# A change to a kernel

A Trainium2 kernel in raw Bass. Each change is traced through the code before it is run; then its result is given, and at the end why.

## The inputs

From the reference program:

~~~python
D_MODEL = 1024
BATCH = 1
SEQ = 1024
DEPTH = 2
CHUNK = 64
Q_BLOCK = 128
HEAD_DIM = 64
EPS = 1e-5
NEG = -1e30
A_HEADS = 4
A_V_DIM = 2 * HEAD_DIM
B_HEADS = 4
B_KV_HEADS = 2
B_GROUP = B_HEADS // B_KV_HEADS
B_WINDOW = 128
B_WIN_CHUNKS = B_WINDOW // CHUNK
C_HEADS = 4
N_ALIBI = A_HEADS + B_HEADS
D_MIX = A_HEADS * A_V_DIM + B_HEADS * HEAD_DIM + C_HEADS * HEAD_DIM
D_FF = 4 * D_MODEL
SPLIT_SIZES = (
    A_HEADS * 2 * HEAD_DIM,
    A_HEADS * 2 * HEAD_DIM,
    A_HEADS * A_V_DIM,
    B_HEADS * HEAD_DIM,
    B_KV_HEADS * HEAD_DIM,
    B_KV_HEADS * HEAD_DIM,
    C_HEADS * HEAD_DIM,
    C_HEADS * HEAD_DIM,
    C_HEADS * HEAD_DIM,
    C_HEADS,
)
D_IN = sum(SPLIT_SIZES)
kernel_name = "hybrid_diff_swa_sink_fox_block"
_drawn_inputs = setup_inputs
def setup_inputs(seed: int = 0) -> dict:
    key = jax.random.key(seed)
    ks = jax.random.split(key, 13)
    nrm = jax.random.normal
    f32 = jnp.float32
    x = nrm(ks[0], (BATCH, SEQ, D_MODEL), f32)
    w_in = nrm(ks[1], (DEPTH, D_MODEL, D_IN), f32) * D_MODEL ** -0.5
    a_lambda = 0.1 * nrm(ks[2], (DEPTH, 4, HEAD_DIM), f32)
    a_subln = 1.0 + 0.02 * nrm(ks[3], (DEPTH, A_V_DIM), f32)
    b_sinks = 0.5 * nrm(ks[4], (DEPTH, B_HEADS), f32)
    c_fbias = 3.0 + 0.5 * nrm(ks[5], (DEPTH, C_HEADS), f32)
    w_out = nrm(ks[6], (DEPTH, D_MIX, D_MODEL), f32) * D_MIX ** -0.5
    g_mix = 1.0 + 0.02 * nrm(ks[7], (DEPTH, D_MODEL), f32)
    g_mlp = 1.0 + 0.02 * nrm(ks[8], (DEPTH, D_MODEL), f32)
    w_up = nrm(ks[9], (DEPTH, D_MODEL, D_FF), f32) * D_MODEL ** -0.5
    w_down = nrm(ks[10], (DEPTH, D_FF, D_MODEL), f32) * D_FF ** -0.5
    g_final = 1.0 + 0.02 * nrm(ks[11], (D_MODEL,), f32)
    return {"x": x, "w_in": w_in, "a_lambda": a_lambda, "a_subln": a_subln, "b_sinks": b_sinks,
            "c_fbias": c_fbias, "w_out": w_out, "g_mix": g_mix, "g_mlp": g_mlp,
            "w_up": w_up, "w_down": w_down, "g_final": g_final}
def setup_inputs(seed=0):
    import zlib
    import numpy as np
    out = dict(_drawn_inputs(seed))
    spreads = {}
    factors = {'a_subln': 4.618, 'b_sinks': 37.517, 'g_final': 23.147, 'c_fbias': 22.976, 'g_mlp': 4.792}
    for name, (base, spread) in spreads.items():
        noise = np.random.default_rng([zlib.crc32(name.encode()), seed]).standard_normal(out[name].shape)
        drawn = base * np.exp(spread * noise) if base else spread * noise
        out[name] = __import__('jax').numpy.asarray(drawn.astype(out[name].dtype))
    for name, factor in factors.items():
        out[name] = (out[name] * factor).astype(out[name].dtype)
    return out
~~~

## The kernel

This version passes the check below. Parts that the changes do not touch are left out, as marked.

~~~python
import math
from contextlib import ExitStack
import numpy as np
import concourse.bass as bass
from concourse import mybir
F32 = mybir.dt.float32
F32R = mybir.dt.float32r
ALU = mybir.AluOpType
ACT = mybir.ActivationFunctionType
AX = mybir.AxisListType
P = 128
BANK = 512
KB = 1024
class Half:
    def __init__(self, index, step, units, slab=None, side=0):
        self.index, self.step, self.units, self.slab, self.side = index, step, units, slab, side
# ... lines 17 to 22 left out
        self.step, self.first, self.half = step, first, half
        self.values = None
        self.pieces, self.ends, self.ended, self.split = [], None, None, []
        self.turns_v = None
# ... lines 27 to 30 left out
def hybrid_encoder(nc, x, w_in, a_lambda, a_subln, b_sinks, c_fbias, w_out, g_mix, g_mlp,
                   w_up, w_down, g_final, out):
    _, S, D = x.shape
    DEPTH = w_in.shape[0]
    HD = a_lambda.shape[2]
    AH, BH, CH = 4, b_sinks.shape[1], c_fbias.shape[1]
# ... lines 37 to 40 left out
    NC = D // P
    NQ = S // P
    GROUPS = F // D
# ... lines 44 to 46 left out
    OFF_BQ = OFF_AV + AH * 2 * HD
# ... lines 48 to 57 left out
    PAIRS = len(ORDER)
    FIRST_A = 4
    SLOPE_A = [2.0 ** (-8.0 * (2 * h + 1) / (AH + BH)) for h in range(AH)]
    SLOPE_B = [2.0 ** (-8.0 * (2 * h + 2) / (AH + BH)) for h in range(BH)]
    SLOPES = [(SLOPE_B[n], SLOPE_B[2 + n]) if g == "B" else (1.0, 1.0) if g == "C" else (SLOPE_A[n],) * 2
              for g, n in ORDER]
    Q, K, V_ = 0, 1, 2
    SLABS = [None, (0, Q), (0, K), (0, V_), (1, Q), (2, K), (2, Q), (2, V_)]
    for p in range(3, PAIRS):
        SLABS += [(p, Q), (p, K), (p, V_)]
    IN = len(SLABS)
# ... lines 69 to 71 left out
    NPARTIAL = 4
# ... lines 73 to 76 left out
    EVACS = IN + NPARTIAL + 8 + GROUPS * 2 * NC
# ... lines 78 to 84 left out
    def kv_slot(p):
        return 0 if ORDER[p][0] == "B" else (p + 1) % 2
# ... lines 87 to 102 left out
    halves, slots = [], []
    def add_half(step, units, slab=None, side=0):
# ... lines 105 to 181 left out
    for t in range(NT):
        now = [s for s in slots if s.step == t and (s.half is None or s.half.slab is None)]
        wide = phases(t) == 2
        for j in range(2):
            at = (j + 2 if len(now) >= 4 else j) if wide else 0
# ... lines 187 to 195 left out
    with ExitStack() as ctx:
        def sem(name):
            return ctx.enter_context(nc.semaphore(name))
# ... lines 199 to 201 left out
        W_AT, REGION_AT, PT_AT = 0, (20 * KB, 84 * KB), 148 * KB
        TMP_AT, RMS_AT, GATE_AT, X_AT, T_AT = 156 * KB, 160 * KB, 164 * KB, 168 * KB, 200 * KB
        w_raw = place("w_raw", [P, NC, P], W_AT)
        w_hi = place("w_hi", [P, 2, NC, P], W_AT + 4 * KB, F32R)
        w_lo = place("w_lo", [P, 2, NC, P], W_AT + 12 * KB, F32R)
# ... lines 207 to 223 left out
        lam_raw = place("lam_raw", [P, DEPTH * 4 * HD], PT_AT + 4 * KB)
        lam_prod_place = place("lam_prod", [P, DEPTH * 2 * HD], PT_AT + 6 * KB)
        sq_sum = place("sq_sum", [P, S], TMP_AT)
        part = place("part", [P, S], TMP_AT)
# ... lines 228 to 231 left out
        o_out = place("o_out", [P, PAIRS, S], X_AT)
        xt = place("xt", [P, NC, S], X_AT)
# ... lines 234 to 246 left out
        NPAR = (2 * DEPTH + 1) * NC
        param = small("param", [P, 64])
        mix_gain = small("mix_gain", [P, DEPTH * NC])
# ... lines 250 to 252 left out
        sink_raw = small("sink_raw", [P, DEPTH * BH])
        sink = small("sink", [P, DEPTH * 4])
        neg_lam = small("neg_lam", [P, DEPTH])
        lam_dot = small("lam_dot", [P, DEPTH * 2])
# ... lines 257 to 268 left out
        o_inv = small("o_inv", [P, AH * NQ])
# ... lines 270 to 272 left out
        ps = [ctx.enter_context(nc.psum_tensor(f"ps{i}", [P, 2 * BANK], F32)) for i in range(4)]
        w_loaded = sem("w_loaded")
        w_hi_done = sem("w_hi_done")
        w_split = sem("w_split")
        slab_done = sem("slab_done")
        last_done = sem("last_done")
        evacuated = sem("evacuated")
# ... lines 280 to 284 left out
        h_hi_done = sem("h_hi_done")
# ... lines 286 to 296 left out
        v_turned = sem("v_turned")
# ... lines 298 to 319 left out
        o_scaled = sem("o_scaled")
        y_ready = sem("y_ready")
        y_turned = sem("y_turned")
        setup_pool = sem("setup_pool")
        setup_dve = sem("setup_dve")
        setup_act = sem("setup_act")
        setup_pe = sem("setup_pe")
        par_loaded = sem("par_loaded")
        bc_loaded = sem("bc_loaded")
# ... lines 329 to 339 left out
        def _(sp):
# ... lines 341 to 343 left out
            sp.wait_ge(setup_pool, 1)
# ... lines 345 to 350 left out
            sp.dma_start(par_raw[NPAR:NPAR + DEPTH, :], a_subln).then_inc(par_loaded, 16)
            sp.dma_start(par_raw[NPAR + DEPTH:NPAR + 2 * DEPTH, F_ROW:P], c_fbias).then_inc(par_loaded, 16)
            def load(l, n, parts):
                if LOADS * l or not isinstance(n, int) or n:
                    sp.wait_ge(w_split, LOADS * l + n)
# ... lines 356 to 360 left out
            for l in range(DEPTH):
                win = w_dram(w_in, l)
                def load_proj(s):
# ... lines 364 to 367 left out
                    if grp == "B" and kind == Q:
                        at = OFF_BQ + HD * n
# ... lines 370 to 375 left out
                if l == 0:
                    for c in range(2, NC, 2):
                        load_x(c)
                    sp.dma_start(lam_raw[:], a_lambda.rearrange("(o l) k d -> o (l k d)", o=1).to_broadcast([P, DEPTH * 4 * HD])).then_inc(bc_loaded, 16)
                    sp.dma_start(sink_raw[:], b_sinks.rearrange("(o l) h -> o (l h)", o=1).to_broadcast([P, DEPTH * BH])).then_inc(bc_loaded, 16)
# ... lines 381 to 388 left out
                def restore(c):
                    sp.wait_ge(turned, NHALF * l + mix_ready[c])
                    sp.dma_start(xt[:, c], x_saved[:, c]).then_inc(x_back[c], 16)
# ... lines 392 to 397 left out
                load(l, EXTRA, [(w_raw[:, NPARTIAL * i:NPARTIAL * (i + 1)].rearrange("p a n -> p (a n)"),
# ... lines 399 to 420 left out
        def _(pool):
            pool.memset(par_raw[:], 0.0).then_inc(setup_pool, 1)
            pool.memset(ident_raw[:], 0.0).then_inc(setup_pool, 1)
            pool.memset(causal_raw[:], 0.0).then_inc(setup_pool, 1)
            pool.iota(far[:], [[-1, S]], base=S - P, channel_multiplier=1,
                      allow_small_or_imprecise_dtypes=True).then_inc(setup_pool, 1)
            pool.iota(near[:], [[-1, 2 * P]], base=P, channel_multiplier=1,
                      allow_small_or_imprecise_dtypes=True).then_inc(setup_pool, 1)
            pool.wait_ge(setup_pool, 5)
            pool.affine_select(out=ident_raw[:], in_=ident_raw[:], compare_op=ALU.not_equal, fill=1.0, base=0,
                               pattern=[[-1, P]], channel_multiplier=1).then_inc(setup_pool, 1)
            pool.affine_select(out=causal_raw[:], in_=causal_raw[:], compare_op=ALU.is_ge, fill=NEG, base=0,
                               pattern=[[-1, P]], channel_multiplier=1).then_inc(setup_pool, 1)
            def norm_squares(n):
                for k in range(NC):
                    pool.wait_ge(squared, NC * n + k + 1)
                    if k == 0:
                        if n:
                            pool.wait_ge(ss_done, n)
                        nc.gpsimd.tensor_tensor(sq_sum[:], ring[0][:], ones[:, 0:1].to_broadcast([P, S]),
                                                ALU.mult).then_inc(sq_added, 1)
                    else:
                        pool.wait_ge(sq_added, NC * n + k)
                        nc.gpsimd.tensor_tensor(sq_sum[:], sq_sum[:], ring[k % 2][:], ALU.add).then_inc(sq_added, 1)
            for l in range(DEPTH):
# ... lines 446 to 457 stand in the diff
                scale_head(1)
                for n in range(OUT, OUT + 3):
                    low_weights(n)
                scale_head(2)
                low_weights(OUT + 3)
                pool.wait_ge(w_hi_done, LOADS * l + EXTRA + 1)
                nc.gpsimd.tensor_tensor(xw_lo[:].rearrange("p i k n -> p (i k) n"), w_raw[:, 0:2 * NPARTIAL],
                                        xw_hi[:].rearrange("p i k n -> p (i k) n").bitcast(F32),
                                        ALU.subtract).then_inc(w_split, 1)
# ... lines 467 to 471 left out
        def _(act):
            A = nc.scalar
            def split_load(l, n):
                act.wait_ge(w_loaded, 32 * LOADS * l + 32 * n + 32)
                if n == EXTRA:
                    A.activation(xw_hi[:].rearrange("p i k n -> p (i k) n"), w_raw[:, 0:2 * NPARTIAL],
                                 ACT.Copy).then_inc(w_hi_done, 1)
                    return
                d = load_done(n)
                if DONE * l + d > 1:
# ... lines 482 to 493 stand in the diff
                act.wait_ge(ss_done, n + 1)
                A.activation(rms_col[:], ps[2][:, 0:NQ], ACT.Sqrt, bias=eps[:, 0:1], scale=1.0 / D).then_inc(rms_done, 1)
            def rms_to_rows(n):
                act.wait_ge(rms_spread, n + 1)
                A.activation(inv_rms[:], ps[2][:], ACT.Copy).then_inc(rms_out, 1)
            for c in range(1, NC, 2):
# ... lines 500 to 505 left out
            for c in range(NC):
                act.wait_ge(x_ready, c + 1)
                A.activation(wide_hi[0][:, c], xt[:, c], ACT.Copy, scale=param[:, c:c + 1]).then_inc(h_hi_done, 1)
# ... lines 509 to 514 left out
            act.drain()
            A.activation(rms_col[:], row_sq[:], ACT.Sqrt, bias=eps[:, 0:1], scale=1.0 / D).then_inc(rms_done, 1)
            for l in range(DEPTH):
                here, there = l % 2, (l + 1) % 2
                q_hi, k_hi, v_parts, probs = q_his[there], k_his[there], v_partss[there], probss[there]
                def part_high(s):
# ... lines 521 to 527 stand in the diff
                    dst = q_hi[:, q_slot(p)] if kind == Q else k_hi[:, kv_slot(p)]
                    A.activation(dst, part[:], ACT.Copy).then_inc(part_hi, 1)
                if l:
                    root_mean_square(2 * l - 1)
                split_load(l, 2)
                rms_to_rows(2 * l)
# ... lines 534 to 545 stand in the diff
                split_load(l, 5)
                act.wait_ge(x_spilled, 16 * NC * (l + 1))
# ... lines 548 to 556 stand in the diff
                    width, at = window(t)[1] * P, (2 * t + j) % 8
                    act.wait_ge(max_done, NT * l + t + 1)
                    total = a_sum[:, n * NQ + i:n * NQ + i + 1] if grp == "A" and j == 0 else row_sum[:, at:at + 1]
                    sl = slope[:, 2 * p + j:2 * p + j + 1]
                    e = A.activation(probs[:, (2 * t + j) % 4, 0:width], probs[:, (2 * t + j) % 4, 0:width], ACT.Exp,
                                     bias=neg_max[:, at:at + 1], scale=sl, accum_out=total)
                    if grp == "B":
                        e = A.activation(sink_exp[:, at:at + 1], sink[:, 4 * l + 2 * p + j:4 * l + 2 * p + j + 1], ACT.Exp,
                                         bias=neg_max[:, at:at + 1], scale=sl)
                    e.then_inc(exp_done, 1)
                def half_high(half):
                    act.wait_ge(turned, NHALF * l + half.index + 1)
                    bank = bank_of(l, half)
                    src = ps[2][:, BANK * bank:BANK * bank + half.blocks * P]
                    if half.slab is not None:
                        c = chunk_of(half.slab)
                        A.activation(wide_hi[here][:, half.slab, at_slab(half)], src, ACT.Copy,
                                     scale=mix_gain[:, NC * l + c:NC * l + c + 1]).then_inc(pt_hi_done, 1)
# ... lines 575 to 577 left out
                    A.activation(pt_hi[:, bank, 0:half.blocks], src.rearrange("p (b q) -> p b q", q=P),
                                 ACT.Copy).then_inc(pt_hi_done, 1)
                def finish_o(t):
# ... lines 581 to 583 left out
                    if grp == "A":
                        if NQ * (AH * l + n) + i:
                            act.wait_ge(o_squared, NQ * (AH * l + n) + i)
                        A.activation(o_junk[:], o_out[:, p, i * P:(i + 1) * P], ACT.Square,
                                     accum_out=o_sq[:, n * NQ + i:n * NQ + i + 1]).then_inc(o_squared, 1)
                        return
                    act.wait_ge(inv_ready, NQ * FIRST_A * l + t + 1)
                    for j in range(2):
                        at = i * P + (HD * n if grp == "B" else HD * j)
                        o = o_out[:, j if grp == "B" else p, at:at + HD]
                        e = A.activation(o, o, ACT.Copy, scale=inv_sum[:, (2 * t + j) % 8:(2 * t + j) % 8 + 1])
                    e.then_inc(o_normed, 1)
                def rms_of_heads(n0, n1):
                    act.wait_ge(o_var, 3 * l + (1 if n0 == 0 else n0))
                    A.activation(o_inv[:, n0 * NQ:n1 * NQ], o_inv[:, n0 * NQ:n1 * NQ], ACT.Sqrt).then_inc(o_rms, 1)
                for s in slots:
                    if s.ended is not None and s.ended < IN:
                        part_high(s.ended)
                    ahead = s.half and s.half.slab is None and s.step > FIRST_A * NQ and s.step % NQ >= 4
                    if ahead:
                        half_high(s.half)
                    for j in s.exps:
                        exponentials(s.step, j)
                    if s.stored is not None:
                        finish_o(s.stored)
                    if s.half and not ahead:
# ... lines 610 to 615 stand in the diff
                    finish_o(slots[-1].summed)
                finish_o(NT - 1)
                rms_of_heads(3, 4)
                for half in MIX_LAST:
                    half_high(half)
                h_hi = wide_hi[there]
                for f, c in enumerate(OFIN):
                    act.wait_ge(evacuated, EVACS * l + IN + NPARTIAL + f + 1)
                    prepare(2 * l, f, c, h_hi, 2 * NC * l + NC + c)
# ... lines 625 to 629 left out
                def next_weights(k, j):
                    act.wait_ge(w_loaded, 32 * (LOADS * l + FFN_LOAD + 2) + 32 * k + 32)
                    act.wait_ge(slab_done, DONE * l + FFN_DONE + 1 + k)
                    A.activation(w_hi[:, w_slot(l, FFN_DONE + j)], w_raw[:], ACT.Copy).then_inc(w_hi_done, 1)
                def hidden(g, m, j):
                    act.wait_ge(evacuated, EVACS * l + FFN_EVAC + 16 * g + 2 * m + (j + 1))
                    A.activation(ring[j][:], ring[j][:], ACT.Square)
                    act.drain()
                    A.activation(u_hi[:, 2 * m + j], ring[j][:], ACT.Copy).then_inc(relu_sq, 1)
# ... lines 639 to 651 left out
                for k in range(NC):
                    act.wait_ge(evacuated, EVACS * l + FFN_EVAC + 16 * (GROUPS - 1) + NC + k + 1)
                    if l + 1 < DEPTH:
                        prepare(2 * l + 1, k, k, wide_hi[there], 2 * NC * (l + 1) + k)
                        spill(k)
                    elif k:
                        act.wait_ge(sq_added, NC * (2 * l + 1) + k - 1)
                        A.activation(ring[k % 2][:], xt[:, k], ACT.Square).then_inc(squared, 1)
                    else:
                        act.wait_ge(sq_added, NC * (2 * l + 1) - 1)
                        A.activation(ring[k % 2][:], xt[:, k], ACT.Square).then_inc(squared, 1)
# ... lines 663 to 666 left out
            for c in range(NC):
# ... lines 668 to 671 left out
                A.activation(turn_in[c % 2][:], xt[:, c], ACT.Copy,
                             scale=param[:, 2 * DEPTH * NC + c:2 * DEPTH * NC + c + 1]).then_inc(y_ready, 1)
        @block.vector
        def _(dve):
# ... lines 676 to 678 left out
            for q, (s_lo, s_hi) in enumerate(SLOPES):
                for j, s in enumerate((s_lo, s_hi)):
                    V.memset(slope[:, 2 * q + j:2 * q + j + 1], s)
                    V.memset(neg_slope[:, 2 * q + j:2 * q + j + 1], -s)
                    V.memset(q_scale[j * HD:(j + 1) * HD, q:q + 1], HD ** -0.5 / s)
            V.memset(mix_gain[:], 1.0)
            dve.wait_ge(setup_pool, 5)
            for t in (far, near):
                V.scalar_tensor_tensor(out=t[:], in0=t[:], scalar=-1.0, in1=t[:], op0=ALU.mult, op1=ALU.min)
            V.drain()
# ... lines 689 to 693 left out
            V.tensor_copy(param[:], ps[1][:, 0:64])
            dve.wait_ge(setup_pool, 7)
            V.tensor_copy(ident_r[:], ident_raw[:])
            V.tensor_copy(causal[:], causal_raw[:])
            V.drain()
            def split_load(l, n):
                dve.wait_ge(w_hi_done, LOADS * l + n + 1)
                j = w_slot(l, load_done(n))
                V.tensor_tensor(w_lo[:, j], w_raw[:], w_hi[:, j].bitcast(F32), ALU.subtract).then_inc(w_split, 1)
            def h_low(count, hi, lo, c, gain):
                dve.wait_ge(h_hi_done, count)
                V.scalar_tensor_tensor(out=lo[:, c], in0=xt[:, c], scalar=param[:, gain:gain + 1],
                                       in1=hi[:, c].bitcast(F32), op0=ALU.mult, op1=ALU.subtract).then_inc(h_split, 1)
            def invert_rms(n):
                dve.wait_ge(rms_done, n + 1)
                V.reciprocal(rms_col[:], rms_col[:]).then_inc(rms_inverted, 1)
            for c in range(NC):
                dve.wait_ge(x_turned, c + 1)
                V.tensor_copy(xt[:, c], ps[2 + c % 2][:]).then_inc(x_ready, 1)
                if c:
                    h_low(c, wide_hi[0], wide_lo[0], c - 1, c - 1)
                if c in (1, 4):
                    split_load(0, c // 4)
            h_low(NC, wide_hi[0], wide_lo[0], NC - 1, NC - 1)
            for l in range(DEPTH):
                here, there = l % 2, (l + 1) % 2
                q_hi, q_lo, k_hi, k_lo = q_his[there], q_los[there], k_his[there], k_los[there]
                v_parts, probs = v_partss[there], probss[there]
                def evacuate(s):
                    dve.wait_ge(slab_done, DONE * l + s + 1)
                    if s > 1:
                        dve.wait_ge(split_done, NSPLIT * l + s - 1)
                    p, kind = SLABS[s]
                    src = ps[s % 2 if s < 4 else 1]
                    if kind == Q:
                        e = V.scalar_tensor_tensor(out=part[:], in0=src[:], scalar=q_scale[:, p:p + 1], in1=inv_rms[:],
                                                   op0=ALU.mult, op1=ALU.mult)
                    else:
                        e = V.tensor_tensor(part[:], src[:], inv_rms[:], ALU.mult)
                    e.then_inc(evacuated, 1)
                def part_low(s):
# ... lines 735 to 741 stand in the diff
                    else:
                        e = V.tensor_tensor(k_lo[:, kv_slot(p)], part[:], k_hi[:, kv_slot(p)].bitcast(F32), ALU.subtract)
                    e.then_inc(split_done, 1)
                invert_rms(2 * l)
# ... lines 746 to 751 stand in the diff
                V.drain()
                V.tensor_tensor(g_tmp, g_tmp, g_in, ALU.subtract)
# ... lines 754 to 766 stand in the diff
                    V.tensor_tensor(lam_prod, lam4[:, :, 0], lam4[:, :, 1], ALU.mult)
# ... lines 768 to 785 stand in the diff
                        lam_init = 0.8 - 0.6 * math.exp(-0.3 * n)
                        V.tensor_tensor(neg_lam[:, n:n + 1], lam_dot[:, 2 * n + 1:2 * n + 2], lam_dot[:, 2 * n:2 * n + 1],
                                        ALU.subtract)
                        V.drain()
                        V.tensor_scalar(neg_lam[:, n:n + 1], neg_lam[:, n:n + 1], -lam_init, None, ALU.add)
                    V.drain()
                def biased_max(t, ph):
# ... lines 793 to 798 left out
                    before = [h.index + 1 for h in halves if h.step is not None and h.step <= t - 2]
# ... lines 800 to 806 left out
                    for j in range(2):
# ... lines 808 to 811 left out
                        else:
                            bias = o_out[:, FIRST_A + 2 * n + j, key0:key1]
                        e = V.tensor_tensor_reduce(out=probs[:, (2 * t + j) % 4, key0:key1],
                                                   in0=ps[0][:, BANK * j:BANK * j + key1 - key0], in1=bias, scale=1.0,
                                                   scalar=row_max[:, a + j:a + j + 1] if ph else -3e38,
                                                   op0=ALU.add, op1=ALU.max, accum_out=to[:, a + j:a + j + 1])
# ... lines 818 to 820 left out
                    V.drain()
                    neg = neg_slope[:, 2 * p:2 * p + 1]
                    if grp == "B":
                        for j in range(2):
                            at = 4 * l + 2 * p + j
                            e = V.tensor_scalar(neg_max[:, a + j:a + j + 1], row_max[:, a + j:a + j + 1], sink[:, at:at + 1],
                                                neg_slope[:, 2 * p + j:2 * p + j + 1], ALU.max, ALU.mult)
                    else:
                        e = V.tensor_scalar(neg_max[:, a:a + 2], to[:, a:a + 2], neg, None, ALU.mult)
                    e.then_inc(max_done, 1)
                def combine(t):
# ... lines 832 to 836 left out
                    V.drain()
                    V.tensor_scalar(lam_ratio[:, c:c + 1], inv_sum[:, c + 1:c + 2], a_sum[:, n * NQ + i:n * NQ + i + 1],
                                    neg_lam[:, l:l + 1], ALU.mult, ALU.mult)
                    V.drain()
                    V.scalar_tensor_tensor(out=probs[:, (2 * t) % 4, 0:width], in0=probs[:, (2 * t + 1) % 4, 0:width],
                                           scalar=lam_ratio[:, c:c + 1], in1=probs[:, (2 * t) % 4, 0:width],
                                           op0=ALU.mult, op1=ALU.add).then_inc(combined, 1)
                def invert_sums(t):
                    c = (2 * t) % 8
                    dve.wait_ge(exp_done, 2 * NT * l + 2 * t + 2)
                    if ORDER[t // NQ][0] == "B":
                        V.tensor_tensor(row_sum[:, c:c + 2], row_sum[:, c:c + 2], sink_exp[:, c:c + 2], ALU.add)
                        V.drain()
                    V.reciprocal(inv_sum[:, c:c + 2], row_sum[:, c:c + 2]).then_inc(inv_ready, 1)
                def half_low(half):
# ... lines 852 to 854 left out
                    if half.slab is not None:
                        c = chunk_of(half.slab)
                        V.scalar_tensor_tensor(out=wide_lo[here][:, half.slab, at_slab(half)], in0=src,
                                               scalar=mix_gain[:, NC * l + c:NC * l + c + 1],
                                               in1=wide_hi[here][:, half.slab, at_slab(half)].bitcast(F32),
                                               op0=ALU.mult, op1=ALU.subtract).then_inc(pt_split, 1)
                        return
                    V.tensor_tensor(pt_lo[:, bank, 0:half.blocks], src.rearrange("p (b q) -> p b q", q=P),
                                    pt_hi[:, bank, 0:half.blocks].bitcast(F32), ALU.subtract).then_inc(pt_split, 1)
                def sum_values(t):
                    p, i = t // NQ, t % NQ
                    grp, n = ORDER[p]
                    dve.wait_ge(pt_used, NUSED * l + max(h.used + 1 for h in halves if h.step == t))
                    at = BANK * (t % 2)
                    if grp == "A":
                        V.tensor_reduce(o_out[:, p, i * P:(i + 1) * P],
                                        ps[3][:, at:at + 2 * P].rearrange("p (h e) -> p e h", h=2), AX.X,
                                        ALU.add).then_inc(o_summed, 1)
                        return
                    both = ps[3][:, at:at + 4 * HD].rearrange("p (m h e) -> p m e h", h=2, e=HD)
                    if grp == "B":
                        dst = o_out[:, 0:2, i * P + HD * n:i * P + HD * n + HD]
                    else:
                        dst = o_out[:, p, i * P:(i + 1) * P].rearrange("p (m e) -> p m e", e=HD)
                    V.tensor_reduce(dst, both, AX.X, ALU.add).then_inc(o_summed, 1)
                def variances(n0, n1):
                    dve.wait_ge(o_squared, NQ * AH * l + NQ * n1)
                    h = slice(n0 * NQ, n1 * NQ)
                    V.scalar_tensor_tensor(out=o_inv[:, h], in0=a_sum[:, h], scalar=EPS, in1=a_sum[:, h],
                                           op0=ALU.mult, op1=ALU.mult)
                    V.drain()
                    V.scalar_tensor_tensor(out=o_inv[:, h], in0=o_sq[:, h], scalar=1.0 / P, in1=o_inv[:, h],
                                           op0=ALU.mult, op1=ALU.add).then_inc(o_var, 1)
                def invert_heads(n0, n1):
                    dve.wait_ge(o_rms, 3 * l + (1 if n0 == 0 else n0))
                    V.reciprocal(o_inv[:, n0 * NQ:n1 * NQ], o_inv[:, n0 * NQ:n1 * NQ]).then_inc(o_inv_done, 1)
                def add_out(k):
                    dve.wait_ge(x_back[k], 16 * (l + 1))
                    dve.wait_ge(slab_done, DONE * l + OUT + k + 1)
                    V.tensor_tensor(xt[:, k], ps[1][:], xt[:, k], ALU.add).then_inc(evacuated, 1)
                dve.wait_ge(x_spilled, 16 * NC * (l + 1))
                for s in slots:
                    t = s.step
                    if s.first and t == 2 * NQ:
                        dve.wait_ge(cum_out, 16 * (l + 1))
                    if s.first and t < NT:
                        biased_max(t, 0)
                    if s.first and t:
                        if ORDER[(t - 1) // NQ][0] == "A":
# ... lines 904 to 912 stand in the diff
                            evacuate(s.ends)
                        else:
                            add_out(s.ends - OUT)
                    if s.half:
# ... lines 917 to 922 stand in the diff
                        variances(*SCALE_AT[t])
                    if t - 1 in SCALE_AT and s.first:
                        invert_heads(*SCALE_AT[t - 1])
                sum_values(NT - 1)
                variances(3, 4)
                invert_heads(3, 4)
                V.drain()
                o = o_out[:, PAIRS - 1].rearrange("p (b e) -> p b e", e=P)
                V.tensor_tensor(o, o, o_inv[:, 3 * NQ:4 * NQ].unsqueeze(2).to_broadcast([P, NQ, P]),
                                ALU.mult).then_inc(o_scaled, 1)
                for half in MIX_LAST:
                    half_low(half)
                h_hi, h_lo = wide_hi[there], wide_lo[there]
                lasts = 0
                for f, c in enumerate(OFIN):
# ... lines 938 to 943 left out
                    V.tensor_tensor(xt[:, c], ps[FINAL_OUT_PS[f]][:], xt[:, c], ALU.add).then_inc(evacuated, 1)
                    h_low(2 * NC * l + NC + f + 1, h_hi, h_lo, c, 2 * NC * l + NC + c)
# ... lines 946 to 950 left out
                def next_weights(k, j):
                    dve.wait_ge(w_hi_done, LOADS * l + FFN_LOAD + 3 + k)
                    z = w_slot(l, FFN_DONE + j)
                    V.tensor_tensor(w_lo[:, z], w_raw[:], w_hi[:, z].bitcast(F32), ALU.subtract).then_inc(w_split, 1)
                def hidden(g, m, j):
                    dve.wait_ge(slab_done, DONE * l + FFN_DONE + 16 * g + 2 * m + (j + 1))
                    V.scalar_tensor_tensor(out=ring[j][:], in0=ps[j][:], scalar=0.0, in1=inv_rms[:], op0=ALU.max,
                                           op1=ALU.mult).then_inc(evacuated, 1)
                    dve.wait_ge(relu_sq, GROUPS * NC * l + NC * g + 2 * m + (j + 1))
                    V.tensor_tensor(u_lo[:, 2 * m + j], ring[j][:], u_hi[:, 2 * m + j].bitcast(F32),
                                    ALU.subtract).then_inc(u_split, 1)
# ... lines 962 to 968 left out
                with dve.Fori(0, GROUPS - 1) as g:
                    up(g)
                    with dve.Fori(0, NC // 2) as m:
                        for j in range(2):
                            dve.wait_ge(slab_done, DONE * l + FFN_DONE + 16 * g + 2 * m + (NC + j + 1))
                            V.tensor_tensor(xt[:, 2 * m + j], ps[j][:], xt[:, 2 * m + j], ALU.add).then_inc(evacuated, 1)
                            next_weights(16 * g + 2 * m + (NC + j), j)
                up(GROUPS - 1)
                for k in range(NC):
                    dve.wait_ge(slab_done, DONE * l + FFN_DONE + 16 * (GROUPS - 1) + NC + k + 1)
                    V.tensor_tensor(xt[:, k], ps[k % 2][:], xt[:, k], ALU.add).then_inc(evacuated, 1)
# ... lines 980 to 986 left out
            V.drain()
            for c in range(NC):
                dve.wait_ge(y_turned, c + 1)
                V.tensor_tensor(rows[:, :, c * P:(c + 1) * P], ps[FINAL_PS[c % 3]][:].rearrange("p (b d) -> p b d", d=P),
                                rms_col[:].unsqueeze(2).to_broadcast([P, NQ, P]), ALU.mult).then_inc(rows_done, 1)
        @block.tensor
        def _(pe):
            T = nc.tensor
            def turn(src, dst, count, done):
                for b in range(count):
                    tr = T.transpose(dst[:, b * P:(b + 1) * P], src[:, b * P:(b + 1) * P], ident)
                tr.then_inc(done, 1)
# ... lines 999 to 1022 left out
            pe.wait_ge(setup_pool, 6)
            turn_x(0)
            pe.wait_ge(par_loaded, 16 * (2 * DEPTH + 3))
            T.transpose(ps[1][:, 0:64], par_raw[:], ident_raw[0:64, 0:64]).then_inc(setup_pe, 1)
            for l in range(DEPTH):
                here, there = l % 2, (l + 1) % 2
                h_hi, h_lo = wide_hi[here], wide_lo[here]
                q_hi, q_lo, k_hi, k_lo = q_his[there], q_los[there], k_his[there], k_los[there]
                v_parts, probs = v_partss[there], probss[there]
                def piece(s, c, p):
                    j = w_slot(l, s)
                    mm = accumulate(p, w_hi[:, j, c], w_lo[:, j, c], h_hi[:, c], h_lo[:, c], c == 0, c == NC - 1)
                    if c == NC - 1:
                        mm.then_inc(slab_done, 1)
                def project(s):
                    pe.wait_ge(w_split, LOADS * l + s + 1)
                    if EVACS * l + s > 1:
                        pe.wait_ge(evacuated, EVACS * l + s - 1)
# ... lines 1041 to 1046 left out
                if l == 0:
                    turn_x(1)
                    for c in range(NC + 3):
                        if c + 2 < NC:
                            turn_x(c + 2)
                        if c < NC:
                            pe.wait_ge(h_split, c + 1)
                            if c == 0:
                                pe.wait_ge(w_split, 1)
# ... lines 1056 to 1058 left out
                        if c >= 3:
                            if c == 3:
                                pe.wait_ge(w_split, 2)
                            piece(1, c - 3, 1)
                else:
                    project(0)
                    sum_squares(2 * l - 1)
# ... lines 1066 to 1073 stand in the diff
                    k0, blocks = window(t)
                    key0, key1 = BANK * ph, min(blocks * P, BANK * (ph + 1))
                    if i == 0 and ph == 0:
                        pe.wait_ge(split_done, NSPLIT * l + max(slab_of(p, Q), slab_of(p, K)))
                    if NPHASE * l + PHASE0[t] + ph:
                        pe.wait_ge(scores_read, NPHASE * l + PHASE0[t] + ph)
                    masked = grp == "C" and key1 == blocks * P
                    for n, (q, k) in enumerate(((q_hi, k_hi), (q_hi, k_lo), (q_lo, k_hi))):
                        for j in range(2):
                            half = slice(j * HD, (j + 1) * HD)
                            mm = T.matmul(ps[0][:, BANK * j:BANK * j + key1 - key0], q[half, q_slot(p), i * P:(i + 1) * P],
                                          k[half, kv_slot(p), k0 * P + key0:k0 * P + key1],
                                          start=(n == 0), stop=(n == 2 and not masked))
                    if masked:
                        for j in range(2):
                            mm = T.matmul(ps[0][:, BANK * j + key1 - key0 - P:BANK * j + key1 - key0], ident_r[:], causal[:],
                                          start=False, stop=True)
                    mm.then_inc(scored, 1)
                def dense(pieces):
                    for s, c in pieces:
# ... lines 1094 to 1100 stand in the diff
                            piece(s, c, 1)
                            continue
                        if c == 0:
                            pe.wait_ge(w_split, LOADS * l + s + 1)
                            if s == OUT:
                                pe.wait_ge(split_done, NSPLIT * l + NSPLIT)
                            else:
                                pe.wait_ge(evacuated, EVACS * l + s)
# ... lines 1109 to 1111 left out
                        mm = accumulate(1, w_hi[:, j, chunk_of(c)], w_lo[:, j, chunk_of(c)], wide_hi[here][:, c],
# ... lines 1113 to 1115 left out
                def turn_half(half):
# ... lines 1117 to 1119 left out
                    if half.slab is not None:
                        if half.slab < FIRST_A:
                            pe.wait_ge(o_normed, NQ * FIRST_A * l + NQ * (half.slab + 1 if half.slab >= 2 else 2))
                        else:
                            pe.wait_ge(o_scaled, AH * l + half.slab - FIRST_A + 1)
                        src = o_out[:, half.slab]
                    elif ORDER[half.step // NQ][0] == "A":
                        pe.wait_ge(combined, NQ * AH * l + half.step - NQ * FIRST_A + 1)
                    at = BANK * bank
                    for j, b0, n in half.units:
                        if half.slab is None:
                            src = probs[:, (2 * half.step + j) % 4]
                            if ORDER[half.step // NQ][0] != "A":
                                pe.wait_ge(exp_done, 2 * NT * l + 2 * half.step + j + 1)
                        for b in range(b0, b0 + n):
                            tr = T.transpose(ps[2][:, at:at + P], src[:, b * P:(b + 1) * P], ident)
                            at += P
                    tr.then_inc(turned, 1)
                def values(half):
                    t = half.step
# ... lines 1140 to 1143 left out
                    if i == 0:
                        pe.wait_ge(split_done, NSPLIT * l + slab_of(p, V_))
                    if half.units[0][:2] == (0, 0) and NT * l + t >= 2:
                        pe.wait_ge(o_summed, NT * l + t - 1)
                    bank, at = bank_of(l, half), 0
                    w = P if grp == "A" else HD
                    for j, b0, n in half.units:
                        o = ps[3][:, BANK * (t % 2) + 2 * w * j:BANK * (t % 2) + 2 * w * (j + 1)]
                        e = slice(0, P) if grp == "A" else slice(j * HD, (j + 1) * HD)
                        for b in range(b0, b0 + n):
                            T.matmul(o.rearrange("p (h e) -> p h e", h=2), pt_hi[:, bank, at],
                                     v_parts[:, kv_slot(p), k0 + b, :, e], start=(b == 0), stop=False)
                            mm = T.matmul(o[:, 0:w], pt_lo[:, bank, at], v_parts[:, kv_slot(p), k0 + b, 0, e],
                                          start=False, stop=(b == blocks - 1))
                            at += 1
                    mm.then_inc(pt_used, 1)
                def out_piece(k, slab, p, start, stop):
                    j = w_slot(l, OUT + k)
                    return accumulate(p, w_hi[:, j, chunk_of(slab)], w_lo[:, j, chunk_of(slab)], wide_hi[here][:, slab],
                                      wide_lo[here][:, slab], start, stop)
                for s in slots:
                    t = s.step
# ... lines 1166 to 1171 stand in the diff
                    dense(s.pieces[:early])
                    if s.second:
                        scores(t, 1)
                    dense(s.pieces[early:])
                    if t == NT:
                        if s.first:
                            pe.wait_ge(scores_read, NPHASE * (l + 1))
                            pe.wait_ge(w_split, LOADS * l + EXTRA + 2)
                        for slab in (0, 1) if s.first else (2, 3):
# ... lines 1181 to 1186 left out
                values(slots[-1].half)
# ... lines 1188 to 1190 left out
                pe.wait_ge(evacuated, EVACS * l + IN + NPARTIAL)
                pe.wait_ge(w_split, LOADS * l + EXTRA + 3)
# ... lines 1193 to 1201 left out
                for f, k in enumerate(OFIN):
# ... lines 1203 to 1207 left out
                    else:
                        pe.wait_ge(evacuated, EVACS * l + IN + NPARTIAL + f - 2)
# ... lines 1210 to 1215 left out
                    pe.wait_ge(w_split, LOADS * l + OUT + k + 2)
# ... lines 1217 to 1221 left out
                def up(g, m, j, between=None):
                    k = 16 * g + 2 * m + j
                    pe.wait_ge(w_split, LOADS * l + FFN_LOAD + 1 + k)
                    pe.wait_ge(evacuated, EVACS * l + FFN_EVAC - 1 + k)
# ... lines 1226 to 1233 left out
                def down(g, m, j):
                    k = 16 * g + 2 * m + (NC + j)
                    pe.wait_ge(w_split, LOADS * l + FFN_LOAD + 1 + k)
                    pe.wait_ge(evacuated, EVACS * l + FFN_EVAC - 1 + k)
# ... lines 1238 to 1282 left out
~~~

## The check

Each version is built for the chip and then run in the instruction-level simulator with its race detector on. The run must end, and the outputs must be finite and agree with the reference within bounds. A version can fail by a data race, a semaphore race, a deadlock, NaN or inf, wrong values, a read of memory that it has not written, or a refusal by the build. The simulator fills memory that was never written with NaN and refuses most reads of bytes that still belong to an earlier tile. The race detector takes semaphore waits and drains, with what follows from them, as order. Queue order serves between TensorE's matmuls and transposes, except in the row-tile case below; on another engine it does not order a compute instruction's write after an earlier compute instruction's read, whatever the distance. It also counts as data races, when nothing orders them, two engines on one PSUM bank and 32-partition quadrant, reads included; two matmuls from different row tiles of one tiling mode into one bank and quadrant; and two Pool instructions in which different Q7 cores both read or both write the same 16 partitions, the cores being counted from each operand's start partition. A wait on an engine's compute instruction covers its earlier compute instructions. Most reads of SBUF or PSUM bytes last written under another tensor's name are refused, padding included.

## Change 1, to the kernel above

~~~diff
--- before.py
+++ after.py
@@ -446,12 +446,17 @@
                 def low_weights(n):
                     pool.wait_ge(w_hi_done, LOADS * l + n + 1)
                     j = w_slot(l, load_done(n))
-                    nc.gpsimd.tensor_tensor(w_lo[:, j], w_raw[:], w_hi[:, j].bitcast(F32), ALU.subtract).then_inc(w_split, 1)
+                    for c in range(0, NC, 2):
+                        low = nc.gpsimd.tensor_tensor(w_lo[:, j, c:c + 2], w_raw[:, c:c + 2], w_hi[:, j, c:c + 2].bitcast(F32),
+                                                      ALU.subtract)
+                    low.then_inc(w_split, 1)
                 def scale_head(n):
                     pool.wait_ge(o_inv_done, 3 * l + (1 if n < 2 else 2))
-                    o = o_out[:, FIRST_A + n].rearrange("p (b e) -> p b e", e=P)
-                    nc.gpsimd.tensor_tensor(o, o, o_inv[:, n * NQ:(n + 1) * NQ].unsqueeze(2).to_broadcast([P, NQ, P]),
-                                            ALU.mult).then_inc(o_scaled, 1)
+                    for b in range(0, NQ, 2):
+                        o = o_out[:, FIRST_A + n, b * P:(b + 2) * P].rearrange("p (b e) -> p b e", e=P)
+                        scaled = nc.gpsimd.tensor_tensor(o, o, o_inv[:, n * NQ + b:n * NQ + b + 2].unsqueeze(2)
+                                                         .to_broadcast([P, 2, P]), ALU.mult)
+                    scaled.then_inc(o_scaled, 1)
                 for n in range(2, IN):
                     low_weights(n)
                 scale_head(0)
@@ -482,12 +487,12 @@
                     act.wait_ge(slab_done, DONE * l + d - 1)
                 A.activation(w_hi[:, w_slot(l, d)], w_raw[:], ACT.Copy).then_inc(w_hi_done, 1)
             def prepare(n, k, c, h_hi, gain, square=True):
+                A.activation(h_hi[:, c], xt[:, c], ACT.Copy,
+                             scale=param[:, bass.ds(gain, 1)]).then_inc(h_hi_done, 1)
                 if square:
                     if NC * n + k >= 2:
                         act.wait_ge(sq_added, NC * n + k - 1)
                     A.activation(ring[k % 2][:], xt[:, c], ACT.Square).then_inc(squared, 1)
-                A.activation(h_hi[:, c], xt[:, c], ACT.Copy,
-                             scale=param[:, bass.ds(gain, 1)]).then_inc(h_hi_done, 1)
             def spill(c):
                 act.dma_start(x_saved[:, c], xt[:, c]).then_inc(x_spilled, 16)
             def root_mean_square(n):
@@ -521,7 +526,7 @@
                     p, kind = SLABS[s]
                     if kind == V_:
                         act.wait_ge(v_turned, NTURNS * l + sum(1 for z in SLABS[1:s + 1] if z[1] == V_))
-                        A.activation(v_parts[:, kv_slot(p), :, 0], ps[1][:].rearrange("p (b d) -> p b d", d=P),
+                        A.activation(v_parts[:, kv_slot(p), :, 0], ps[3 if s == 3 else 1][:].rearrange("p (b d) -> p b d", d=P),
                                      ACT.Copy).then_inc(part_hi, 1)
                         return
                     act.wait_ge(evacuated, EVACS * l + s + 1)
@@ -534,12 +539,12 @@
                 act.wait_ge(evacuated, EVACS * l + 1)
                 g_in, g_tmp = cum[96:P], gate_tmp[96:P]
                 A.activation(g_tmp, g_in, ACT.Abs, bias=param[96:P, NPAR + DEPTH + l:NPAR + DEPTH + l + 1])
+                part_high(1)
                 act.drain()
                 A.activation(g_tmp, g_tmp, ACT.Exp, scale=-1.0)
                 act.drain()
                 A.activation(g_tmp, g_tmp, ACT.Ln, bias=1.0).then_inc(gate_log, 1)
                 split_load(l, 3)
-                part_high(1)
                 split_load(l, 4)
                 part_high(2)
                 part_high(3)
@@ -548,9 +553,6 @@
                 act.wait_ge(cum_stored, 16 * (l + 1))
                 act.dma_start(o_out[:, FIRST_A:FIRST_A + CH].rearrange("p h s -> p (h s)"),
                               cum_saved[l:l + 1].to_broadcast([P, CH * S])).then_inc(cum_out, 16)
-                if l == 0:
-                    act.wait_ge(setup_dve, 1)
-                    A.activation(lam_dot[:], lam_dot[:], ACT.Exp).then_inc(setup_act, 1)
                 def exponentials(t, j):
                     p, i = t // NQ, t % NQ
                     grp, n = ORDER[p]
@@ -610,6 +612,9 @@
                         half_high(s.half)
                     for n in s.split:
                         split_load(l, n)
+                    if l == 0 and s.step == 4 and s.first:
+                        act.wait_ge(setup_dve, 1)
+                        A.activation(lam_dot[:], lam_dot[:], ACT.Exp).then_inc(setup_act, 1)
                     if s.step in SCALE_AT and s.first:
                         rms_of_heads(*SCALE_AT[s.step])
                 if slots[-1].summed is not None:
@@ -735,7 +740,7 @@
                     p, kind = SLABS[s]
                     dve.wait_ge(part_hi, NSPLIT * l + s)
                     if kind == V_:
-                        e = V.tensor_tensor(v_parts[:, kv_slot(p), :, 1], ps[1][:].rearrange("p (b d) -> p b d", d=P),
+                        e = V.tensor_tensor(v_parts[:, kv_slot(p), :, 1], ps[3 if s == 3 else 1][:].rearrange("p (b d) -> p b d", d=P),
                                             v_parts[:, kv_slot(p), :, 0].bitcast(F32), ALU.subtract)
                     elif kind == Q:
                         e = V.tensor_tensor(q_lo[:, q_slot(p)], part[:], q_hi[:, q_slot(p)].bitcast(F32), ALU.subtract)
@@ -746,6 +751,8 @@
                 dve.wait_ge(rms_out, 2 * l + 1)
                 dve.wait_ge(slab_done, DONE * l + 1)
                 V.tensor_tensor(cum[96:P], ps[0][96:P], inv_rms[96:P], ALU.mult).then_inc(evacuated, 1)
+                evacuate(1)
+                part_low(1)
                 dve.wait_ge(gate_log, l + 1)
                 g_in, g_tmp = cum[96:P], gate_tmp[96:P]
                 V.tensor_scalar(g_in, g_in, param[96:P, NPAR + DEPTH + l:NPAR + DEPTH + l + 1], 0.0, ALU.add, ALU.min)
@@ -754,13 +761,21 @@
                 V.drain()
                 V.tensor_tensor_scan(g_in, ones[96:P, 0:1].to_broadcast([32, S]), g_tmp, 0.0, ALU.mult, ALU.add)\
                     .then_inc(cum_ready, 1)
-                evacuate(1)
-                part_low(1)
                 evacuate(2)
                 part_low(2)
                 evacuate(3)
                 part_low(3)
-                if l == 0:
+                def sinks():
+                    dve.wait_ge(bc_loaded, 32)
+                    for n in range(DEPTH):
+                        for p in range(2):
+                            for j in range(2):
+                                at = 4 * n + 2 * p + j
+                                h = 2 * j + p
+                                V.tensor_scalar(sink[:, at:at + 1], sink_raw[:, n * BH + h:n * BH + h + 1], 1.0 / SLOPE_B[h],
+                                                None, ALU.mult)
+                    V.drain()
+                def first_constants():
                     dve.wait_ge(bc_loaded, 32)
                     lam4 = lam_raw[:].rearrange("p (a k d) -> p a k d", k=2, d=HD)
                     lam_prod = lam_prod_place[:].rearrange("p (a d) -> p a d", d=HD)
@@ -768,18 +783,13 @@
                     V.drain()
                     V.tensor_reduce(lam_dot[:], lam_prod, AX.X, ALU.add).then_inc(setup_dve, 1)
                     for n in range(DEPTH):
-                        for p in range(2):
-                            for j in range(2):
-                                at = 4 * n + 2 * p + j
-                                h = 2 * j + p
-                                V.tensor_scalar(sink[:, at:at + 1], sink_raw[:, n * BH + h:n * BH + h + 1], 1.0 / SLOPE_B[h],
-                                                None, ALU.mult)
-                    for n in range(DEPTH):
                         lam_init = 0.8 - 0.6 * math.exp(-0.3 * n)
                         for c in range(AH):
                             V.tensor_scalar(mix_gain[:, n * NC + c:n * NC + c + 1], param[:, NPAR + n:NPAR + n + 1],
                                             1.0 - lam_init, None, ALU.mult)
                     V.drain()
+                if l == 0:
+                    sinks()
                 def lambdas():
                     dve.wait_ge(setup_act, 1)
                     for n in range(DEPTH):
@@ -904,9 +914,11 @@
                             combine(t - 1)
                         else:
                             invert_sums(t - 1)
+                    if s.turns_v is not None:
+                        part_low(s.ended)
                     if s.second:
                         biased_max(t, 1)
-                    if s.ended is not None and s.ended < IN:
+                    if s.ended is not None and s.ended < IN and s.turns_v is None:
                         part_low(s.ended)
                     if s.ends is not None:
                         if s.ends < IN:
@@ -917,6 +929,8 @@
                         half_low(s.half)
                     if s.summed is not None:
                         sum_values(s.summed)
+                    if l == 0 and t == 2 and s.first:
+                        first_constants()
                     if l == 0 and t == NQ and s.first:
                         lambdas()
                     if t in SCALE_AT and s.first:
@@ -1066,8 +1080,6 @@
                     project(1)
                 project(2)
                 project(3)
-                pe.wait_ge(evacuated, EVACS * l + 4)
-                turn(part, ps[1], NQ, v_turned)
                 def scores(t, ph):
                     p, i = t // NQ, t % NQ
                     grp = ORDER[p][0]
@@ -1094,7 +1106,7 @@
                         if s < IN:
                             if c == 0:
                                 pe.wait_ge(w_split, LOADS * l + s + 1)
-                                if SLABS[s - 1][1] == V_:
+                                if SLABS[s - 1][1] == V_ and s > 4:
                                     pe.wait_ge(split_done, NSPLIT * l + s - 1)
                                 else:
                                     pe.wait_ge(evacuated, EVACS * l + s)
@@ -1166,6 +1178,9 @@
                     early = max(min(2, len(s.pieces)), len(s.pieces) - 1)
                     if s.first and t < NT:
                         scores(t, 0)
+                    if s is slots[0]:
+                        pe.wait_ge(evacuated, EVACS * l + 4)
+                        turn(part, ps[3], NQ, v_turned)
                     if s.turns_v is not None:
                         pe.wait_ge(evacuated, EVACS * l + slab_of(s.turns_v, V_) + 1)
                         turn(part, ps[1], NQ, v_turned)
~~~

### Trace

1. Hunks in order.
- Pool `low_weights`: one subtract becomes four over `c:c+2`; last one increments `w_split`. `scale_head`: four multiplies over two blocks each; last increments `o_scaled`.
- ACT `prepare`: the `h_hi` copy (`h_hi_done`) moves ahead of the `sq_added` wait and Square.
- ACT `part_high` and DVE `part_low`: slab 3 is read from `ps[3]`.
- ACT: `part_high(1)` moves before the gate drain. The Exp of `lam_dot` moves to step 4.
- DVE: `evacuate(1)`, `part_low(1)` move before the `gate_log` wait. Constants split into `sinks()` (before the slots) and `first_constants()` (slot t == 2), touching `lam_raw`, `lam_prod`, `lam_dot`, `mix_gain`.
- DVE slots: `part_low` moves earlier where `turns_v` is set.
- PE: V turn of slab 3 moves into `slots[0]`, into `ps[3]`; the `split_done` wait in `dense` applies only for `s > 4`.

2. Pool pieces. NC = 8, so c = 0, 2, 4, 6 cover chunks 0..7 of `w_lo[:, j]`, disjoint. `low.then_inc(w_split, 1)` fires once per load, so the counts `LOADS * l + n` hold, and a wait on it covers the three earlier pieces. For the heads, b = 0, 2, 4, 6 give columns 0..255 up to 768..1023, with inverse columns `n*8+b` and the next. Each reads and writes only its own block, from partition 0, so every Q7 core keeps its own partitions. All operands are SBUF. Nothing is wrong here.

3. `prepare`. Could the earlier copy overwrite something that the `sq_added` wait protected? In `prepare(2*l, f, c, ...)` ACT first waits `evacuated` at IN + NPARTIAL + f + 1. That increment follows PE's out-projection matmul, and PE has by then finished its reads of queries, values and probabilities. At the layer end the wait is on the last group's down result, after all `up` matmuls. The reverse question: `h_hi_done` no longer covers the same chunk's Square read of `xt`. DVE next rewrites `xt` in the FFN, after `inv_rms` for 2l+1. That depends on `rms_done`, ACT issues it after all the Squares, and it needs `ss_done`, which needs `sq_added`, which needs `squared`. Ordered.

4. The gate section. DVE increments `evacuated` to 1 with `cum`, then `evacuate(1)` waits `slab_done` 2 and gives `evacuated` 2. ACT does Abs, then `part_high(1)` waits `evacuated` 2 and gives `part_hi` 1. DVE `part_low(1)` waits `part_hi` 1, gives `split_done` 1, then waits `gate_log`. ACT reaches Ln with no further DVE wait. There is no cycle. The drain still stands between Abs and Exp, and `g_in` is changed only after `gate_log`.

5. V of slab 3. PE: `scores(0, 0)` waits `split_done` max(1, 2) = 2, supplied by `part_low(2)`. It then waits `evacuated` 4 and turns `part` into `ps[3]`. DVE reaches `evacuate(3)` with `slab_done` 4 and `split_done` 2, then `part_low(3)` waits `part_hi` 3; ACT gets `v_turned` from PE. No engine needs the result of `biased_max(0, 0)` meanwhile, so this does not lock.
Bank use: does `values` of step 0 write `ps[3]` while ACT or DVE reads it? At i == 0 it waits `split_done` NSPLIT*l + 3, which `part_low(3)` gives after ACT's read. Earlier readers of `ps[3]` among the printed lines include DVE (`xt` copies, `sum_values`, final adds), covered by `evacuated` 4.

6. `dense` with s = 4: `SLABS[3]` is V, but `s > 4` is false, so PE waits `evacuated` 4. `ps[1]` was last read by `evacuate(3)`, the fourth evacuation. The turn no longer uses `ps[1]`. `part` is rewritten by `evacuate(4)` only after `split_done` 3, hence after PE's turn. Slab 8 keeps the `split_done` 7 wait. Closed.

7. Slot `part_low` before `biased_max(t, 1)`. It needs `part_hi`, which ACT issues at the slot's start after `v_turned`. PE's turn is placed before the slot's pieces and before `scores(t, 1)`. ACT `part_high(s.ended)` precedes its exponentials. No new dependence on `biased_max(t, 1)` is created.

8. `sinks()` waits `bc_loaded` 32, both DMAs, and writes `sink` followed by a drain. ACT reads `sink` after `max_done`. `sink_raw` is a `small` tensor.

9. `first_constants()` reads `lam_raw` in slot t == 2. Who holds those bytes then? The placement is `place("lam_raw", [P, DEPTH * 4 * HD], PT_AT + 4 * KB)`: 512 words, 2 KiB, bytes 152..154 KiB. `lam_prod_place` is at `PT_AT + 6 * KB`, 256 words, bytes 154..155 KiB. The PT area runs from 148 KiB to TMP_AT = 156 KiB, 8 KiB. The placement lines of `pt_hi` and `pt_lo` are left out. Their use fixes the size: `bank_of` selects one of the two 512-column halves of `ps[2]`, so each holds 2 banks × 4 blocks × 128 × 4 B = 4 KiB. Two such tensors fill exactly the 8 KiB that PT_AT names, so one of them, apparently `pt_lo`, spans 152..156 KiB.

10. Are they written before slot 2's `first_constants()`? In each slot ACT runs `half_high(s.half)` and DVE `half_low(s.half)`. `biased_max(t)` considers halves with `h.step <= t - 2`, because `probs` has four rows indexed `(2t + j) % 4`. Thus step 0's half is turned no later than step 2 begins, and the slot at t = 1, where `invert_sums(0)` runs, is its natural place. The slot construction is left out, so the exact slot is an inference. In slot 2 itself, `half_low(s.half)` also stands above `if l == 0 and t == 2 and s.first`.

11. Run by hand: slot 1, half of step 0, one block for each of two heads. `pt_lo[:, bank, 0:2]` receives 1 KiB. In bank 0 it is 152..153 KiB, the first half of `lam_raw` (layer 0's four vectors). In slot 2 the next half goes to the other bank, 154 KiB onwards. Then `V.tensor_tensor(lam_prod, lam4[:, :, 0], lam4[:, :, 1], ALU.mult)` reads `lam_raw`, whose bytes were last written as `pt_lo`. That read is refused. In the earlier version the product and reduction ran ahead of the slot loop, before any half. Were the order of the two tensors swapped, `pt_hi` would cover the same bytes.

12. What else follows there? The product writes `lam_prod` over a `pt_lo` bank that PE's `values` may be reading, with no wait on `pt_used` in `first_constants()`. That would be a race, and lambda would be wrong too. The write belongs to the same instruction as the refused read, and the wrong lambda comes after it in instruction order. The semaphore side is sound: `setup_dve` at t = 2, Exp at step 4, `setup_act` read at t = 8. `mix_gain` is first read with slab halves, which need `o_normed` at 16 or more.

13. Weighing: Pool, gate, `ps[3]` and `prepare` changes close on printed waits. The moved read of `lam_raw` meets bytes already reused for the transposed probabilities, on every schedule, since DVE's own program puts `half_low` before it. The forecast is a refused read of another tensor's bytes; the race over `lam_prod` ranks second, and wrong values third. The remaining doubt is the unseen placement of `pt_lo`.

Verdict before the run: it reads memory that it has not written, or goes out of bounds (chance of passing: 8 in 100).

### Result

The version read memory that it had not written, or went out of bounds.

~~~text
RuntimeError: Attempt to read data for sbuf tensor lam_raw_79 (id: 36) accessed memory that's potentially conflicting with
  - pt_lo_74 (line 201, 
~~~

## Trying a fix

Step 11 found it: the message refuses `lam_raw` because its bytes conflict with `pt_lo`. Only the product and reduction must precede the slot loop, so they join `sinks()`, whose closing drain also protects `lam_prod`. The `mix_gain` writes touch no bytes of the PT area and stay in slot 2.

~~~diff
--- before.py
+++ after.py
@@ -768,4 +768,9 @@
                 def sinks():
                     dve.wait_ge(bc_loaded, 32)
+                    lam4 = lam_raw[:].rearrange("p (a k d) -> p a k d", k=2, d=HD)
+                    lam_prod = lam_prod_place[:].rearrange("p (a d) -> p a d", d=HD)
+                    V.tensor_tensor(lam_prod, lam4[:, :, 0], lam4[:, :, 1], ALU.mult)
+                    V.drain()
+                    V.tensor_reduce(lam_dot[:], lam_prod, AX.X, ALU.add).then_inc(setup_dve, 1)
                     for n in range(DEPTH):
                         for p in range(2):
@@ -777,10 +782,4 @@
                     V.drain()
                 def first_constants():
-                    dve.wait_ge(bc_loaded, 32)
-                    lam4 = lam_raw[:].rearrange("p (a k d) -> p a k d", k=2, d=HD)
-                    lam_prod = lam_prod_place[:].rearrange("p (a d) -> p a d", d=HD)
-                    V.tensor_tensor(lam_prod, lam4[:, :, 0], lam4[:, :, 1], ALU.mult)
-                    V.drain()
-                    V.tensor_reduce(lam_dot[:], lam_prod, AX.X, ALU.add).then_inc(setup_dve, 1)
                     for n in range(DEPTH):
                         lam_init = 0.8 - 0.6 * math.exp(-0.3 * n)
~~~

Both lambda reads now precede every `half_low`, and the drain ending `sinks()` orders them before `pt_lo` is written. `setup_dve` still rises once, and ACT waits for it at step 4. No space is added. What remains is a second fault hidden by the refusal, in the moved gate section, the `ps[3]` turn or the earlier `part_low`; their printed waits close, but several slot and placement lines are left out. Chance of passing: 82 in 100.

The patched version passed the check.

The pass confirms that reading `lam_raw` and `lam_prod` ahead of every `half_low` cures the fault; the patched version was not run on a chip. It gives up the part of the change that delayed the product and reduction, while `mix_gain` stays in slot 2. "must precede the slot loop" is too strong: preceding the first write of `pt_lo` is enough, with a drain or a wait that orders the reads before it. "touch no bytes of the PT area" rests on left-out lines of `small`.

## Why change 1 failed

The rule that decides the case is in the check's text: most reads of SBUF or PSUM bytes last written under another tensor's name are refused, and the read of `lam_raw` was one of them. Before the change, the product and reduction stood ahead of the slot loop, with a drain after them, and this protected them.

By the code, a chip would be harmed too: the overwritten bytes would enter `lam_dot` and `neg_lam`, giving a wrong lambda with no error (not run).

The trace in hindsight. The forecast was right. Steps 9 to 11 decided it: 2 KiB at 152 KiB, and `half_low` ahead of the moved read. The shape and place of `pt_lo` in step 9, and the slot, block count and bank sequence in steps 10 and 11, rested on left-out lines or a guess. The result settles that `pt_lo` overlaps `lam_raw` and was written first; it does not settle which slot or bank wrote it. Step 3 is incomplete: it names only the FFN as the next writer of `xt`, but after the layer-end `prepare` calls the same bytes, at `X_AT`, are next written as `o_out`, and it does not check the Square reads against that. The race of step 12, `lam_prod` written over a bank that `values` may read, was not reached by the run. The patched version does not have it, since the product is written in `sinks()`, before any probability half exists.

To carry over. When a setup computation is moved later in a kernel that places tensors by hand at shared addresses, list every tensor placed over its inputs and scratch. Check that the inputs are still read before any of those tensors is written, that the scratch is used only while none of them holds live data, and that a wait or a drain gives this order.
